# A change to a kernel

A Trainium2 kernel in raw Bass. Each change is traced through the code before it is run; then its result is given, and at the end why.

## The inputs

From the reference program:

~~~python
D_MODEL = 1024
BATCH = 1
SEQ = 1024
DEPTH = 1
DEC_BATCH = 8
DEC_SEQ = 8
PAST_LEN = 8192
PAGE_SIZE = 128
D_MIX = D_MODEL
RG_WIDTH = D_MIX // 2
RG_HEADS = 8
RG_HEAD_DIM = RG_WIDTH // RG_HEADS
CONV_WIDTH = 4
RG_C = 8.0
GLA_WIDTH = D_MIX - RG_WIDTH
GLA_HEADS = 4
GLA_DV = GLA_WIDTH // GLA_HEADS
GLA_DK = GLA_DV // 2
GLA_KEY_WIDTH = GLA_HEADS * GLA_DK
GLA_GATE_RANK = 16
GLA_GATE_NORMALIZER = 16.0
GLA_CHUNK = 32
D_FF = 2816
N_MEM = 256
XA_HEADS = 4
XA_HEAD_DIM = D_MODEL // XA_HEADS
EPS = 1e-6
OFF_RG_X = 0
OFF_RG_Y = OFF_RG_X + RG_WIDTH
OFF_Q = OFF_RG_Y + RG_WIDTH
OFF_K = OFF_Q + GLA_KEY_WIDTH
OFF_V = OFF_K + GLA_KEY_WIDTH
OFF_G = OFF_V + GLA_WIDTH
OFF_A = OFF_G + GLA_WIDTH
D_IN = OFF_A + GLA_GATE_RANK
kernel_name = "hymba_rglru_gla_macaron_memxattn_step"
~~~

The reference program's inputs, by name, type and shape:

~~~text
x_prompt: float32 [1, 1024, 1024]
x_sample: float32 [8, 8, 1024]
cache_mem_k: float32 [8, 256, 4, 256]
cache_mem_v: float32 [8, 256, 4, 256]
state_conv: float32 [8, 3, 512]
state_rglru: float32 [8, 512]
state_gla: float32 [8, 4, 64, 128]
mem_prompt: float32 [1, 256, 1024]
ffn1_norm: float32 [1024]
ffn1_w_gate: float32 [1024, 2816]
ffn1_w_up: float32 [1024, 2816]
ffn1_w_down: float32 [2816, 1024]
mix_norm: float32 [1024]
w_in: float32 [1024, 2576]
conv_w: float32 [4, 512]
conv_b: float32 [512]
rg_w_a: float32 [8, 64, 64]
rg_b_a: float32 [8, 64]
rg_w_x: float32 [8, 64, 64]
rg_b_x: float32 [8, 64]
rg_lambda: float32 [512]
rg_out_norm: float32 [512]
gla_w_a2: float32 [16, 256]
gla_b_a2: float32 [256]
gla_out_norm: float32 [128]
w_out: float32 [1024, 1024]
xattn_norm: float32 [1024]
mem_norm: float32 [1024]
w_cq: float32 [1024, 1024]
w_ck: float32 [1024, 1024]
w_cv: float32 [1024, 1024]
w_co: float32 [1024, 1024]
ffn2_norm: float32 [1024]
ffn2_w_gate: float32 [1024, 2816]
ffn2_w_up: float32 [1024, 2816]
ffn2_w_down: float32 [2816, 1024]
final_norm: float32 [1024]
~~~

## The kernel

This version passes the check below. Parts that the changes do not touch are left out, as marked.

~~~python
from contextlib import ExitStack
import concourse.bass as bass
from concourse import mybir
P = 128
D = 1024
KT = D // P
FF = 2816
FT = FF // P
SEQ, NSEQ, TS = 1024, 8, 8
SAMPLE = NSEQ * TS
TOK = SEQ + SAMPLE
MEM = 256
HEADS = 4
RANK = 16
# ... lines 15 to 17 left out
NS = [384, 384, 320]
NMAX = 384
# ... lines 20 to 35 left out
ITS = FT // 2
FFN_TILES = 6 * ITS
STAGE_TILES = {"rg": (0, 8), "gla": (8, 12), "out": (20, 8), "memk": (28, 8), "memv": (36, 8), "cq": (44, 8), "co": (52, 8)}
STAGES = [("rg", 0), ("gla", 0), ("rg", 1), ("out", 0), ("gla", 1), ("rg", 2), ("out", 1), ("gla", 2),
          ("memk", 0), ("memv", 0), ("out", 2), ("cq", 0), ("co", 0), ("cq", 1), ("co", 1), ("cq", 2), ("co", 2)]
FIRST = {}
_t = 0
for _s in STAGES:
    FIRST[_s] = _t
# ... lines 45 to 50 stand in the diff
    def __init__(self, kind, n, groups, rows, N, outs):
        self.kind, self.n, self.groups, self.rows, self.N, self.outs = kind, n, groups, rows, N, outs
        self.T = (N + P - 1) // P
NORMS = {}
AFTER_XA = [("xan", 1), ("xan", 2), ("ffn2", 0)]
def _norm(kind, n):
# ... lines 57 to 67 left out
    before = list(NORMS.values())
# ... lines 69 to 77 left out
TURN = {}
# ... lines 79 to 162 left out
def program(nc, a, out):
# ... lines 164 to 166 left out
    with ctx:
        def at(name, shape, offset, dtype=F32):
            offset = (offset + 31) // 32 * 32
            size = 4
            for s in shape[1:]:
                size *= s
            assert offset + size <= end, (name, offset + size - end)
            return nc.alloc_sbuf_tensor_at(name, shape, dtype, offset=offset), offset + size
        x, o = at("x", [P, KT, TOK], base)
        sq, o = at("sq", [P, 4, NMAX], o)
        cst, o = at("cst", [P, NC_A], o)
        vec, o = at("vec", [P, NV], o)
# ... lines 179 to 189 stand in the diff
            a_hi[n], o = at(f"a_hi{n}", [P, KT, NS[n]], o, F32R)
            a_lo[n], o = at(f"a_lo{n}", [P, KT, NS[n]], o, F32R)
        h_hi, h_lo = [None] * 2, [None] * 2
        frow, _ = at("frow", [P, 4, TOK], o)
# ... lines 194 to 197 left out
        sq_b, _ = at("sq_b", [P, 4, NMAX], o - 4 * 2 * NMAX)
# ... lines 199 to 203 left out
        S, _ = at("S", [P, 8, 2, P], hole_hi)
        qm, q = at("qm", [P, 2, KT, SAMPLE], hole_hi)
        pt0, _ = at("pt0", [P, 2 * HEADS, P], q)
        cmix, q = at("cmix", [P, NCONST - NC_A], hole_lo)
        pt1, _ = at("pt1", [P, 2 * HEADS, P], q)
# ... lines 209 to 213 left out
        pr, _ = at("pr", [P, 2, HEADS, MEM], hole_raw)
        assert q <= operands
        o = operands
        xn_hi, o = at("xn_hi", [P, KT, NMAX], o, F32R)
        xn_lo, o2 = at("xn_lo", [P, KT, NMAX], o, F32R)
# ... lines 219 to 221 left out
        s0_b, _ = at("s0_b", [P, 2, 2, P], q)
        I, _ = at("I", [P, 4, NMAX], o + 4 * 4 * NMAX)
        o = o2
        mo_lo, o2 = at("mo_lo", [P, KT, NMAX], o, F32R)
        s0_a, _ = at("s0_a", [P, NSEQ - 2, 2, P], o)
        Z, q = at("Z", [P, 2, NMAX], o)
        E_, _ = at("E_", [P, 2, NMAX], q)
        T_, _ = at("T_", [P, 4, NMAX], o + 4 * 4 * NMAX)
        osb, _ = at("osb", [P, 4, NMAX], o + 4 * 4 * NMAX)
        qa, _ = at("qa", [P, KT, NMAX], o)
# ... lines 232 to 237 left out
        memx, _ = at("memx", [P, KT, MEM], o2)
# ... lines 239 to 243 left out
        w_al_hi, o = at("w_al_hi", [P, KT, RANK], o, F32R)
# ... lines 245 to 254 left out
        R, o = at("R", [P, 4, NMAX], o)
# ... lines 256 to 266 left out
        def sem(name):
            return ctx.enter_context(nc.semaphore(name))
        raw_in = [sem(f"raw_in{k}") for k in range(6)]
        x_in = [sem(f"x_in{n}") for n in range(3)]
        const_in, mix_in, mem_in, state_in, s0_in = [sem(k) for k in ("const_in", "mix_in", "mem_in", "state_in", "s0_in")]
# ... lines 272 to 277 stand in the diff
        squared, summed, sq_used = sem("squared"), sem("summed"), sem("sq_used")
        scaled, normed = sem("scaled"), sem("normed")
        bank_full = [sem(f"bank_full{b}") for b in range(8)]
        bank_free = [sem(f"bank_free{b}") for b in range(8)]
        dve_chain, act_chain = sem("dve_chain"), sem("act_chain")
        lam_done, wal_done = sem("lam_done"), sem("wal_done")
        taps_in, taps_out = sem("taps_in"), sem("taps_out")
        conv_done, mult_ready, rg_out = sem("conv_done"), sem("mult_ready"), sem("rg_out")
        decay_done, root_mult, y_done = sem("decay_done"), sem("root_mult"), sem("y_done")
        soft_done, eneg_done, edb_done, silug_done = [sem(k) for k in ("soft_done", "eneg_done", "edb_done", "silug_done")]
        b_out, db_out, qk_out = sem("b_out"), sem("db_out"), sem("qk_out")
        max_done, pr_done, ohi_done = sem("max_done"), sem("pr_done"), sem("ohi_done")
        qm_done, ss_done, sv_done = sem("qm_done"), sem("ss_done"), sem("sv_done")
# ... lines 291 to 293 left out
        def fill_wait(eng, *key):
            b, used, _ = TURN[key]
            if used:
                eng.wait_ge(bank_free[b], used)
        def full_wait(eng, *key):
            b, _, filled = TURN[key]
# ... lines 300 to 304 left out
        def read_wait(eng, *key):
            b, used, _ = TURN[key]
# ... lines 307 to 318 left out
        GATE_UP_STEPS = 6 * ITS
        DOWNS = 3 * KT * ITS
        def wait_source(eng, kind, n):
            if kind == "ffn1":
                eng.wait_ge(x_in[n], 16)
            elif kind == "mix":
                eng.wait_ge(x_added, DOWNS - 3 * KT + KT * (n + 1))
# ... lines 326 to 335 left out
            elif kind == "ffn2":
                eng.wait_ge(evicted, FIRST["co", n] + 8)
            elif kind == "fin":
                eng.wait_ge(x_added, 2 * DOWNS - 3 * KT + KT * (n + 1))
        def squares(kind, q):
            return sq_b if kind == "fin" and q else sq
        def rows_apart(kind, n):
            return kind in ("ffn1", "fin") or kind == "ffn2" and n > 0
        @block.sync
        def _(sp):
            def load_x(n):
                sp.dma_start(x[:, :, tokens(n)], a["x"].rearrange("(k p) t -> p k t", p=P)[:, :, tokens(n)]).then_inc(x_in[n], 16)
# ... lines 348 to 368 stand in the diff
                        sp.wait_ge(ss_done, i - 2)
                    elif i - 3 == NSEQ - 1:
                        full_wait(sp, "sc", 2, 2, 1)
                    else:
# ... lines 373 to 381 stand in the diff
                    sp.dma_start(cmix[:, :], a["consts"][:, NC_A:NCONST]).then_inc(mix_in, 16)
                    sp.dma_start(bd[:, :, :], a["gates"]).then_inc(mix_in, 16)
                    sp.dma_start(w_a2[:, :], a["w_a2"]).then_inc(mix_in, 16)
# ... lines 385 to 396 stand in the diff
                    read_wait(sp, "kv", 2, 1, 3)
                    sp.dma_start(out["s_s"][:, 0:NSEQ - 2], s0_a[:, :, :, :]).then_inc(states_stored, 16)
                    sp.dma_start(out["s_s"][:, NSEQ - 2:NSEQ], s0_b[:, :, :, :]).then_inc(states_stored, 16)
                    sp.dma_start(out["s_p"], S[:, (SEQ // CH) % 8, :, :]).then_inc(states_stored, 16)
                if t == FIRST["out", 2] + 3:
                    sp.wait_ge(evicted, FIRST["memv", 0] + 8)
                    sp.dma_start(out["mem_k"], kmem[:, :, :]).then_inc(stored, 16)
                    sp.dma_start(out["mem_v"], vmem[:, :, :]).then_inc(stored, 16)
# ... lines 405 to 413 stand in the diff
                    if h == 0:
                        sp.wait_ge(normed, p.out0 + 1)
                    else:
                        read_wait(sp, "rb", "fin", n, 0)
                    sp.dma_start(out["y"].rearrange("(k p) t -> p k t", p=P)[:, 4 * h:4 * h + 4, tokens(n)], yb[:, 4 * h:4 * h + 4, tokens(n)])\
                      .then_inc(y_stored, 16)
            sp.wait_ge(y_stored, 16 * 6)
        @block.gpsimd
        def _(pool):
            def low(slot_, count):
# ... lines 424 to 444 stand in the diff
            def link(ins):
                chain[0] += 1
                ins.then_inc(act_chain, 1)
                act.wait_ge(act_chain, chain[0])
            def prep(slot_, uses):
                act.wait_ge(raw_in[slot_], 16 * uses)
                nc.scalar.activation(w_hi_sb[:, slot_, :], raw[:, slot_, :], ACT.Copy).then_inc(w_hi, 1)
            mix_uses = MIX_TILES // RING
# ... lines 453 to 463 stand in the diff
                    if q == 0:
                        wait_source(act, kind, n)
                        before = [k for k, v in NORMS.items() if v.index == p.index - 1]
                        if before and not rows_apart(*before[0]):
                            act.wait_ge(normed, p.out0)
                    if kind == "fin":
                        act.wait_ge(sq_used, p.sq0 + q - 1)
                        act.wait_ge(hid_done, 2 * GATE_UP_STEPS)
                    elif p.sq0 + q:
                        act.wait_ge(sq_used, p.sq0 + q)
                    nc.scalar.activation(squares(kind, q)[:, :, 0:p.N], norm_source(kind, n, q), ACT.Square).then_inc(squared, 1)
            def norm_root(kind, n):
                p = NORMS[kind, n]
                act.wait_ge(sq_used, p.sq0 + p.quads)
                m = p.groups * p.T
                if p.index >= 2:
                    act.wait_ge(scaled, p.index - 1)
                ins = nc.scalar.activation(st[:, p.index % 2, 0, 0:m], bank("st", kind, n)[:, 0:m], ACT.Sqrt, bias=vec[:, V_EPS:V_EPS + 1],
                                           scale=1.0 / (P * p.rows))
                release(ins, "st", kind, n)
            def norm(kind, n):
                norm_squares(kind, n)
                norm_root(kind, n)
            def ffn(f):
                kinds = (("ffn1", "mix"), ("ffn2", "fin"))[f]
                def step(q0, s, first):
                    _, n = ffn_step(first, s)
                    act.wait_ge(gu_done, f * GATE_UP_STEPS + q0 + s + 1)
                    if f or not first or s >= 2:
                        act.wait_ge(h_done, f * GATE_UP_STEPS + q0 + s - 1)
                    N = NS[n]
                    nc.scalar.activation(sil[:, s % 2, 0:N], ps[:, 4 + 2 * (s % 2), 0:N], ACT.Silu).then_inc(silu_done, 1)
                def body(it, first, last):
                    q0 = 6 * it
                    if first:
                        if f == 0:
# ... lines 500 to 507 stand in the diff
                        norm_root(kinds[0], 1)
                    step(q0, 0, first)
# ... lines 510 to 541 stand in the diff
                    body(it, False, False)
                body(ITS - 1, False, True)
            act.wait_ge(const_in, 32)
            ffn(0)
# ... lines 546 to 557 stand in the diff
                N = NS[n]
                if j in (4, 5):
                    if j == 4:
                        act.wait_ge(wal_done, 2)
# ... lines 562 to 596 left out
            def gla_gate(n):
                N = NS[n]
                act.wait_ge(evicted, FIRST["gla", n] + 12)
# ... lines 600 to 617 left out
            def states():
                act.wait_ge(rg_out, 3)
                act.wait_ge(taps_out, 2)
                act.dma_start(memx[:, :, :], a["mem"].rearrange("(k p) t -> p k t", p=P)).then_inc(mem_in, 16)
# ... lines 622 to 624 left out
                act.dma_start(out["conv_p"], taps_p[:, :, :]).then_inc(stored, 16)
                act.dma_start(out["conv_s"], taps_s[:, :, :, :]).then_inc(stored, 16)
# ... lines 627 to 633 stand in the diff
                        rg_act(n, j)
                    if j == 4:
# ... lines 636 to 639 left out
                    if j == 8 and n < 2:
                        norm_squares("mix", n + 1, (1,))
                if n < 2:
                    norm_root("mix", n + 1)
                gla_keys(n, 0)
                if n == 2:
                    states()
# ... lines 647 to 699 stand in the diff
                act.wait_ge(max_done, i + 1)
                if i >= 2:
                    full_wait(act, "pt", (i - 2) // TT, (i - 2) % TT, 1)
                for h in range(HEADS):
                    ins = nc.scalar.activation(pr[0:w, i % 2, h, :], bank("sc", n, t, h // 2)[0:w, (h % 2) * MEM:(h % 2 + 1) * MEM], ACT.Exp,
# ... lines 705 to 714 left out
            def out_hi(n, t):
                w = P if NPROMPT[n] > t * P else SAMPLE
                if w == P:
                    for q in range(2):
                        full_wait(act, "pv", n, t, q)
                        nc.scalar.activation(mo_hi[:, 4 * q:4 * q + 4, t * P:t * P + P],
                                             bank("pv", n, t, q)[:, :].rearrange("p (a i) -> p a i", a=4), ACT.Copy).then_inc(ohi_done, 1)
                    return
                for q in range(2):
                    full_wait(act, "pv", n, t, q)
                    ins = nc.scalar.activation(pr[0:SAMPLE, (TT * n + t) % 2, 2 * q:2 * q + 2, :],
                                               bank("pv", n, t, q)[0:SAMPLE, :].rearrange("p (a i) -> p a i", a=2), ACT.Copy)
                    release(ins, "pv", n, t, q)
                full_wait(act, "ot", 2)
                nc.scalar.activation(mo_hi[:, :, t * P:t * P + w], bank("ot", 2)[:, 0:8 * w].rearrange("p (a i) -> p a i", a=8), ACT.Copy)\
# ... lines 730 to 742 stand in the diff
                softmax(n, 2)
                probs_copy(n, 1)
                out_hi(n, 0)
# ... lines 746 to 755 stand in the diff
        @block.vector
        def _(dve):
# ... lines 758 to 782 left out
            def norm_rows(kind, n, between=None):
# ... lines 784 to 787 left out
                for half in range(p.groups * p.rows // 4):
                    for r in range(4):
                        row = 4 * half + r
# ... lines 791 to 809 left out
                    src = rowbuf
# ... lines 811 to 814 left out
                    if kind == "rgo":
                        hi, lo = mo_hi[:, 0:4, 0:N], mo_lo[:, 0:4, 0:N]
                    elif kind == "glo":
                        hi, lo = mo_hi[:, 4:8, 0:N], mo_lo[:, 4:8, 0:N]
                    elif kind in ("ffn1", "ffn2"):
                        hi, lo = a_hi[n][:, rows, :], a_lo[n][:, rows, :]
                    else:
                        hi, lo = xn_hi[:, rows, 0:N], xn_lo[:, rows, 0:N]
                    link(nc.vector.tensor_copy(hi, src))
                    nc.vector.tensor_tensor(lo, src, hi.bitcast(F32), ALU.subtract).then_inc(normed, 1)
                    dve.wait_ge(normed, p.out0 + half + 1)
                    if between and half == 0:
                        between()
            def norm_wait_free(kind, n):
                if kind == "mix" and n == 0:
                    dve.wait_ge(gu_done, GATE_UP_STEPS)
                if kind == "mix" and n:
                    dve.wait_ge(tile_done, FIRST["gla", n - 1] + 12)
                if kind == "mem":
                    dve.wait_ge(tile_done, FIRST["gla", 2] + 12)
                if kind == "rgo" and n == 2:
                    dve.wait_ge(states_stored, 16 * 3)
                if kind == "xan":
                    if n == 0:
                        dve.wait_ge(tile_done, FIRST["memv", 0] + 8)
                    else:
                        dve.wait_ge(tile_done, FIRST["cq", n - 1] + 8)
                if kind == "ffn2" and n == 0:
                    dve.wait_ge(tile_done, FIRST["cq", 2] + 8)
            def norm(kind, n):
                norm_head(kind, n)
                norm_wait_free(kind, n)
                norm_rows(kind, n)
            def ffn(f):
                G, X, Q = f * GATE_UP_STEPS, f * DOWNS, 3 * KT
                kinds = (("ffn1", "mix"), ("ffn2", "fin"))[f]
                def body(it, first, last=False):
                    q0 = 6 * it
                    for s in range(6):
# ... lines 854 to 867 left out
                        dve.wait_ge(silu_done, G + q0 + s + 1)
                        if f or not first or s >= 2:
                            dve.wait_ge(hid_done, G + q0 + s - 1)
                        nc.vector.tensor_tensor(hf[:, s % 2, 0:N], sil[:, s % 2, 0:N], ps[:, b + 1, 0:N], ALU.mult).then_inc(h_done, 1)
                        if f or not first:
                            dve.wait_ge(down_done, X + Q * it - Q + KT * (n + 1))
                        dve.wait_ge(h_done, G + q0 + s + 1)
                        nc.vector.tensor_copy(h_hi[ft][:, tokens(n)], hf[:, s % 2, 0:N]).then_inc(hhi_done, 1)
                        dve.wait_ge(hhi_done, G + q0 + s + 1)
                        nc.vector.tensor_tensor(h_lo[ft][:, tokens(n)], hf[:, s % 2, 0:N], h_hi[ft][:, tokens(n)].bitcast(F32), ALU.subtract)\
                          .then_inc(hid_done, 1)
                    for n in range(3):
                        def add(m):
                            d = X + Q * it + KT * n + m
                            dve.wait_ge(down_done, d + 1)
# ... lines 883 to 897 left out
                body(0, True)
                with dve.Fori(1, ITS - 1) as it:
# ... lines 900 to 918 stand in the diff
                    if j < 4:
                        np_ = NPROMPT[n]
                        if n == 2:
                            nc.vector.tensor_copy(xs[:, j, :, 3:3 + TS], ps[:, t % RING, np_:N].rearrange("p (b t) -> p b t", t=TS))
                        ins = nc.vector.tensor_copy(xbuf[:, j, 3:3 + np_], ps[:, t % RING, 0:np_])
# ... lines 924 to 935 left out
            def evict_values(n):
                t = FIRST["gla", n]
                dve.wait_ge(tile_done, t + 4)
# ... lines 939 to 944 left out
            def rg_conv(n):
                np_, N = NPROMPT[n], NS[n]
                dve.wait_ge(evicted, FIRST["rg", n] + 4)
# ... lines 948 to 995 left out
            def low_rank(n):
                N = NS[n]
                full_wait(dve, "low", n)
                ins = nc.vector.tensor_copy(al[:, 0:N], bank("low", n)[0:RANK, 0:N])
# ... lines 1000 to 1022 left out
            def gla_scaled(n):
# ... lines 1024 to 1026 left out
                dve.wait_ge(evicted, FIRST["gla", n] + 8)
# ... lines 1028 to 1073 left out
            dve.wait_ge(down_done, DOWNS)
# ... lines 1075 to 1080 left out
            dve.wait_ge(wal_done, 1)
            nc.vector.tensor_tensor(w_al_lo[:, :, :], R[:, 0, 0:KT * RANK].rearrange("p (k r) -> p k r", k=KT),
                                    w_al_hi[:, :, :].bitcast(F32), ALU.subtract).then_inc(wal_done, 1)
# ... lines 1084 to 1092 left out
            link(nc.vector.tensor_scalar(rgc[:, 4, :], vec[:, V_LAM:V_LAM + 4], -1.0, 0.0, ALU.mult, ALU.max))
            link(nc.vector.tensor_tensor(rgc[:, 3, :], rgc[:, 3, :], rgc[:, 4, :], ALU.add))
            link(nc.vector.tensor_scalar(rgc[:, 5, :], rgc[:, 3, :], 8.0, None, ALU.mult))
# ... lines 1096 to 1103 stand in the diff
                    evict("gla", n, j)
                    if n < 2 and j in (5, 10):
                        norm_sum("mix", n + 1, j // 10)
# ... lines 1107 to 1113 left out
                if n < 2:
                    norm_wait_free("mix", n + 1)
# ... lines 1116 to 1118 left out
                    norm_rows("mix", n + 1, first_half_of_tile_1)
# ... lines 1120 to 1135 left out
                else:
# ... lines 1137 to 1140 left out
                    norm_wait_free("mem", 0)
# ... lines 1142 to 1154 left out
                    for j in range(5, 8):
                        evict("memk", 0, j)
                    norm_head("glo", n)
# ... lines 1158 to 1165 stand in the diff
                        ins.then_inc(evicted, 4)
                    norm_sum("xan", 0, 0)
                for j in range(8 if n < 2 else 4):
# ... lines 1169 to 1207 left out
            def sample_queries(lo, hi):
                if lo == 0:
                    dve.wait_ge(evicted, FIRST["cq", 2] + 8)
# ... lines 1211 to 1218 left out
            norm_wait_free("xan", 0)
# ... lines 1220 to 1222 left out
            for n in range(3):
                beside = AFTER_XA[n]
# ... lines 1225 to 1242 left out
                norm_wait_free(*beside)
# ... lines 1244 to 1248 left out
            dve.wait_ge(evicted, MIX_TILES)
# ... lines 1250 to 1255 left out
        def _(pe):
# ... lines 1257 to 1276 left out
            def norm_spread(kind, n):
                p = NORMS[kind, n]
                if kind == "mix" and n:
                    pe.wait_ge(evicted, FIRST["gla", n - 1] + 12)
# ... lines 1281 to 1289 left out
            def norm(kind, n):
                norm_stats(kind, n)
# ... lines 1292 to 1298 stand in the diff
                        ft, n = ffn_step(first, s)
                        if first and s == 0 and f == 0:
                            norm("ffn1", 0)
                        if first and s in (0, 2):
                            norm_stats(kinds[0], n + 1, (0,))
                        if first and ft == 0:
                            pe.wait_ge(normed, NORMS[kinds[0], n].out0 + 1)
                        if n == 0:
                            pe.wait_ge(w_lo, T0 + 6 * it + 2 * ft + 2)
                        if f or not first or s >= 2:
                            pe.wait_ge(h_done, G + 6 * it + s - 1)
                        for u in range(2):
                            w = 2 * ft + u
                            for k in range(KT):
                                if first and ft == 0 and u == 0 and k == 4:
                                    pe.wait_ge(normed, NORMS[kinds[0], n].out0 + 2)
                                c = slice(k * P, k * P + P)
                                ins = split_mm(ps[:, 4 + 2 * (s % 2) + u, 0:NS[n]], w_hi_sb[:, w, c], w_lo_sb[:, w, c],
                                               a_hi[n][:, k, :], a_lo[n][:, k, :], k == 0, k == KT - 1)
                            if u:
                                ins.then_inc(gu_done, 1)
                            if first and s in (0, 2) and u == 0:
                                norm_stats(kinds[0], n + 1, (1,))
                            if first and s in (0, 2) and u:
                                norm_spread(kinds[0], n + 1)
                    pe.wait_ge(w_lo, T0 + 6 * it + 6)
                    for n in range(3):
                        pe.wait_ge(hid_done, G + 6 * it + (2 * n + 2 if first else 3 + n + 1))
                        for m in range(KT):
                            if last and n == 1 and m == 4:
                                pe.wait_ge(h_done, G + GATE_UP_STEPS)
                                norm_stats(kinds[1], 0, (0,))
                            if last and n == 2 and m == 4:
                                norm_spread(kinds[1], 0)
                            if f or not first or KT * n + m >= 4:
                                pe.wait_ge(x_added, X + Q * it + KT * n + m - 3)
                            c = slice(m * P, m * P + P)
                            for ft in range(2):
                                ins = split_mm(ps[:, m % 4, 0:NS[n]], w_hi_sb[:, 4 + ft, c], w_lo_sb[:, 4 + ft, c],
                                               h_hi[ft][:, tokens(n)], h_lo[ft][:, tokens(n)], ft == 0, ft == 1)
                            ins.then_inc(down_done, 1)
                        if last and n == 1:
                            norm_stats(kinds[1], 0, (1,))
                body(0, True)
# ... lines 1343 to 1350 stand in the diff
                    if norm_of and k in (0, 4):
                        pe.wait_ge(normed, NORMS[norm_of].out0 + k // 4 + 1)
                    c = slice(k * P, k * P + P)
                    ins = split_mm(ps[:, k4, 0:N], w_hi_sb[:, k4, c], w_lo_sb[:, k4, c], hi[:, k, 0:N], lo[:, k, 0:N],
                                   k == 0, k == KT - 1)
                ins.then_inc(tile_done, 1)
# ... lines 1357 to 1371 stand in the diff
                        for i in range((N + P - 1) // P):
                            r = slice(i * P, min(N, i * P + P))
                            w = r.stop - r.start
                            nc.tensor.matmul(ps[0:w, i, :], hi[:, k, r], w_hi_sb[:, k4, c], start=(k == 0), stop=False)
                            nc.tensor.matmul(ps[0:w, i, :], lo[:, k, r], w_hi_sb[:, k4, c], start=False, stop=False)
                            ins = nc.tensor.matmul(ps[0:w, i, :], hi[:, k, r], w_lo_sb[:, k4, c], start=False, stop=(k == KT - 1))
                    ins.then_inc(tile_done, 1)
# ... lines 1379 to 1384 left out
            def low_rank(n):
                N = NS[n]
                if n == 0:
                    pe.wait_ge(wal_done, 2)
                fill_wait(pe, "low", n)
# ... lines 1390 to 1393 left out
            def decay_logits(n):
                N = NS[n]
                read_wait(pe, "low", n)
# ... lines 1397 to 1414 left out
                        ins = nc.tensor.matmul(bank("at", n, t, e)[0:w, p * w:p * w + w], qk[rows, 2 + p, cols], qk[rows, p, cols],
                                               start=True, stop=True)
# ... lines 1417 to 1431 left out
            def gla_b(n, t):
# ... lines 1433 to 1448 left out
                for p in range(2):
                    for at_, width, state in parts:
                        last = p == 1 and at_ + width == w
# ... lines 1452 to 1471 left out
            pe.wait_ge(x_added, DOWNS)
            tiles(FIRST["rg", 0], 2, xn_hi, xn_lo, NS[0], ("mix", 0))
            for n in range(3):
                low_rank(n)
                token_tiles(FIRST["gla", n], xn_hi, xn_lo, NS[n])
                decay_logits(n)
                gates(n)
                tiles(FIRST["gla", n] + 4, 1, xn_hi, xn_lo, NS[n])
                if n < 2:
                    norm_stats("mix", n + 1, (0,))
                tiles(FIRST["gla", n] + 8, 1, xn_hi, xn_lo, NS[n])
                if n < 2:
                    norm_stats("mix", n + 1, (1,))
                    norm_spread("mix", n + 1)
                gla_a(n, 0)
                gla_a(n, 1)
                if n == 2:
                    pe.wait_ge(evicted, FIRST["gla", 2] + 12)
                    norm_stats("mem", 0, (0,))
# ... lines 1491 to 1497 stand in the diff
                    norm_stats("rgo", n)
                    gla_b(n, 1)
# ... lines 1500 to 1509 left out
                else:
                    norm_stats("mem", 0, (1,))
                    gla_a(n, 2)
# ... lines 1513 to 1519 stand in the diff
                    gla_sample_kv(0, 4)
                    memk_tile(2)
# ... lines 1522 to 1542 left out
            def scores(n, t):
                i = TT * n + t
                if t == 0:
                    pe.wait_ge(evicted, FIRST["cq", n] + 8)
# ... lines 1547 to 1623 left out
            for n in range(3):
                beside = AFTER_XA[n]
                tiles(FIRST["cq", n], 1, xn_hi, xn_lo, NS[n], ("xan", n))
                norm_stats(*beside, (0,))
                tiles(FIRST["cq", n] + 4, 1, xn_hi, xn_lo, NS[n])
# ... lines 1629 to 1650 left out
                    tiles(FIRST["co", n], 2, mo_hi, mo_lo, NS[n])
                else:
                    tiles(FIRST["co", n], 2, mo_hi, mo_lo, NS[n])
# ... lines 1654 to 1659 left out
def kernel(**inputs):
# ... lines 1661 to 1673 left out
    rg, q, k, v, g, low = np.split(w_in, [1024, 1280, 1536, 2048, 2560], axis=1)
    mix_tiles = np.concatenate([tiles(rg), wide(v), tiles(q), tiles(k), tiles(g), tiles(i["w_out"]), tiles(i["w_ck"]), wide(i["w_cv"]),
# ... lines 1676 to 1733 left out
~~~

## The check

Each version is built for the chip and then run in the instruction-level simulator with its race detector on. The run must end, and the outputs must be finite and agree with the reference within bounds. A version can fail by a data race, a semaphore race, a deadlock, NaN or inf, wrong values, a read of memory that it has not written, or a refusal by the build. The simulator fills memory that was never written with NaN and refuses most reads of bytes that still belong to an earlier tile.

## Change 1, to the kernel above

~~~diff
--- before.py
+++ after.py
@@ -45,6 +45,9 @@
     _t += STAGE_TILES[_s[0]][1]
 MIX_TILES = _t
 RING = 4
+ROWS = sum(v[1] for v in STAGE_TILES.values())
+STAGED = ROWS // (ITS - 1)
+assert STAGED * (ITS - 1) == ROWS and STAGED == 6
 def ffn_step(first, s):
     return (s % 2, s // 2) if first else (s // 3, s % 3)
 class Norm:
@@ -179,11 +182,14 @@
         rgc, o = at("rgc", [P, 8, 4], o)
         st, o = at("st", [P, 2, 2, 12], o)
         o = (o + 63) // 64 * 64
-        w_hi_sb, o = at("w_hi_sb", [P, 6, 1024], o, F32R)
-        ffn_lo = o
-        w_lo_sb, o = at("w_lo_sb", [P, 6, 1024], o, F32R)
-        raw, o = at("raw", [P, 6, 1024], o)
-        operands = o
+        w_sb, ffn_end = at("w_sb", [P, 2, 6, 1024], o, F32R)
+        w_raw, _ = at("w_raw", [P, 2, 6, 1024], o)
+        w_hi_sb, w_lo_sb, raw = w_sb[:, 0], w_sb[:, 1], w_raw[:, 1]
+        ffn_lo = o + 6 * 4096
+        st_w, _ = at("st_w", [P, 3, 2, 1024], ffn_end, F32R)
+        st_raw, operands = at("st_raw", [P, 3, 2, 1024], ffn_end)
+        o = operands
+        split = nc.dram_tensor("split", [ROWS, P, 2, 1024], F32, kind="Internal").ap()
         yb, _ = at("yb", [P, KT, TOK], operands)
         a_hi, a_lo = [None] * 3, [None] * 3
         for n in range(3):
@@ -272,6 +278,8 @@
         kc_in = [sem(f"kc_in{k}") for k in range(3)]
         stored, states_stored, y_stored = sem("stored"), sem("states_stored"), sem("y_stored")
         w_hi, w_lo = sem("w_hi"), sem("w_lo")
+        stage_in, stage_out = [sem(f"stage_in{k}") for k in range(3)], [sem(f"stage_out{k}") for k in range(3)]
+        stage_hi, stage_lo = sem("stage_hi"), sem("stage_lo")
         gu_done, silu_done, h_done, hhi_done, hid_done = [sem(k) for k in ("gu_done", "silu_done", "h_done", "hhi_done", "hid_done")]
         down_done, x_added = sem("down_done"), sem("x_added")
         tile_done, evicted = sem("tile_done"), sem("evicted")
@@ -348,21 +356,54 @@
             load_x(0)
             sp.dma_start(cst[:, :], a["consts"][:, 0:NC_A]).then_inc(const_in, 16)
             sp.dma_start(vec[:, 0:NV], a["vectors"]).then_inc(const_in, 16)
-            def ffn_loads(f, it, first):
+            def ffn_load(f, it, k):
                 src = [a[f"ffn{f + 1}_{w}"] for w in ("gate", "up", "gate", "up", "down", "down")]
+                half = (0, 0, 1, 1, 0, 1)[k]
+                sp.dma_start(raw[:, k, :], src[k][bass.ds(2 * it + half, 1), :, :].rearrange("a p n -> p (a n)")).then_inc(raw_in[k], 16)
+            def stage_load(it, j):
+                if not (isinstance(it, int) and it == 0 and j < 3):
+                    sp.wait_ge(stage_out[j % 3], 16 * (2 * it + j // 3))
+                sp.dma_start(st_raw[:, j % 3, 1, :], a["mix_tiles"][bass.ds(STAGED * it + j, 1), :, :].rearrange("a p n -> p (a n)"))\
+                  .then_inc(stage_in[j % 3], 16)
+            def stage_store(it, j):
+                sp.wait_ge(stage_lo, STAGED * it + j + 1)
+                sp.dma_start(split[bass.ds(STAGED * it + j, 1), :, :, :].rearrange("a p h n -> p (a h) n"), st_w[:, j % 3, :, :].bitcast(F32))\
+                  .then_inc(stage_out[j % 3], 16)
+            def ffn_loads(f):
+                G, X = f * GATE_UP_STEPS, f * DOWNS
                 for k in range(6):
-                    if not first:
-                        sp.wait_ge(w_lo, f * (FFN_TILES + MIX_TILES) + 6 * it + k - 5)
-                    elif f and k < RING:
-                        sp.wait_ge(w_lo, FFN_TILES + MIX_TILES - RING + k + 1)
+                    if f and k < RING:
+                        sp.wait_ge(tile_done, MIX_TILES - RING + k + 1)
                     elif f and k == RING:
                         sp.wait_ge(evicted, MIX_TILES)
                         sp.wait_ge(stored, 16 * 5)
                     elif k in (2, 4):
                         load_x(k // 2)
-                    half = (0, 0, 1, 1, 0, 1)[k]
-                    sp.dma_start(raw[:, k, :], src[k][bass.ds(2 * it + half, 1), :, :].rearrange("a p n -> p (a n)"))\
-                      .then_inc(raw_in[k], 16)
+                    ffn_load(f, 0, k)
+                def body(it, first):
+                    if f == 0:
+                        for j in range(3):
+                            stage_load(it, j)
+                    sp.wait_ge(gu_done, G + 6 * it + (5 if first else 3))
+                    ffn_load(f, it + 1, 0)
+                    ffn_load(f, it + 1, 1)
+                    if f == 0:
+                        for j in range(3):
+                            stage_store(it, j)
+                        for j in range(3, 6):
+                            stage_load(it, j)
+                    sp.wait_ge(gu_done, G + 6 * it + 6)
+                    ffn_load(f, it + 1, 2)
+                    ffn_load(f, it + 1, 3)
+                    if f == 0:
+                        for j in range(3, 6):
+                            stage_store(it, j)
+                    sp.wait_ge(down_done, X + 3 * KT * (it + 1))
+                    ffn_load(f, it + 1, 4)
+                    ffn_load(f, it + 1, 5)
+                body(0, True)
+                with sp.Fori(1, ITS - 1) as it:
+                    body(it, False)
             def cache_loads():
                 for i in range(3, 2 * NSEQ):
                     if i - 3 < NSEQ - 1:
@@ -373,9 +414,9 @@
                         sp.wait_ge(sv_done, i - 2 - NSEQ)
                     src = a["cache_k"][i, :, :] if i < NSEQ else a["cache_v"][i - NSEQ, :, :]
                     sp.dma_start(kc[:, i % 3, :], src).then_inc(kc_in[i % 3], 16)
-            ffn_loads(0, 0, True)
-            with sp.Fori(1, ITS) as it:
-                ffn_loads(0, it, False)
+            ffn_loads(0)
+            for k in range(3):
+                sp.wait_ge(stage_out[k], 16 * 2 * (ITS - 1))
             for t in range(MIX_TILES):
                 if t == 4:
                     sp.wait_ge(down_done, DOWNS)
@@ -385,12 +426,15 @@
                     sp.dma_start(h0[:, :, :], a["h0"]).then_inc(mix_in, 16)
                     sp.dma_start(R[:, 0, 0:KT * RANK], a["w_alow"]).then_inc(mix_in, 16)
                     sp.dma_start(taps_s[:, :, :, :], a["conv0"]).then_inc(state_in, 16)
-                if t == FIRST["co", 2] + 6:
+                if t == FIRST["co", 2] + 4:
                     cache_loads()
                 stage = max((s for s in STAGES if FIRST[s] <= t), key=lambda s: FIRST[s])
                 row = STAGE_TILES[stage[0]][0] + t - FIRST[stage]
-                sp.wait_ge(w_lo, FFN_TILES + t - RING + 1 if t >= RING else FFN_TILES - 6 + t + 1)
-                sp.dma_start(raw[:, t % RING, :], a["mix_tiles"][row, :, :]).then_inc(raw_in[t % RING], 16)
+                if t < RING:
+                    sp.wait_ge(gu_done, GATE_UP_STEPS)
+                else:
+                    sp.wait_ge(tile_done, t - RING + 1)
+                sp.dma_start(w_sb[:, :, t % RING, :].bitcast(F32), split[row, :, :, :]).then_inc(raw_in[t % RING], 16)
                 if t == FIRST["memk", 0] + 7:
                     for b in range(NSEQ):
                         read_wait(sp, "kvs", b)
@@ -405,9 +449,7 @@
                 if t == FIRST["cq", 2]:
                     for i in range(3):
                         sp.dma_start(kc[:, i, :], a["cache_k"][i, :, :]).then_inc(kc_in[i], 16)
-            ffn_loads(1, 0, True)
-            with sp.Fori(1, ITS) as it:
-                ffn_loads(1, it, False)
+            ffn_loads(1)
             for n in range(3):
                 p = NORMS["fin", n]
                 for h in range(2):
@@ -424,21 +466,35 @@
                 pool.wait_ge(w_hi, count)
                 nc.gpsimd.tensor_tensor(w_lo_sb[:, slot_, :], raw[:, slot_, :], w_hi_sb[:, slot_, :].bitcast(F32), ALU.subtract)\
                   .then_inc(w_lo, 1)
-            with pool.Fori(0, ITS) as it:
-                for k in range(6):
-                    low(k, 6 * it + k + 1)
-            for k in range(3):
-                low(k, FFN_TILES + k + 1)
+            def stage_low(it, j):
+                pool.wait_ge(stage_hi, STAGED * it + j + 1)
+                nc.gpsimd.tensor_tensor(st_w[:, j % 3, 1, :], st_raw[:, j % 3, 1, :], st_w[:, j % 3, 0, :].bitcast(F32), ALU.subtract)\
+                  .then_inc(stage_lo, 1)
+            def ffn(f):
+                before = f * FFN_TILES
+                for k in range(4):
+                    low(k, before + k + 1)
+                with pool.Fori(0, ITS - 1) as it:
+                    low(4, before + 6 * it + 5)
+                    low(5, before + 6 * it + 6)
+                    if f == 0:
+                        for j in range(3):
+                            stage_low(it, j)
+                    for k in range(4):
+                        low(k, before + 6 * it + 7 + k)
+                    if f == 0:
+                        for j in range(3, 6):
+                            stage_low(it, j)
+                low(4, before + 6 * ITS - 1)
+                low(5, before + 6 * ITS)
+            ffn(0)
             pool.wait_ge(state_in, 16)
             nc.gpsimd.tensor_copy(xs[:, :, :, 0:3], taps_s[:, :, :, :]).then_inc(taps_in, 1)
             pool.wait_ge(taps_in, 1)
             pool.wait_ge(evicted, FIRST["rg", 2] + 4)
             nc.gpsimd.tensor_copy(taps_s[:, :, :, :], xs[:, :, :, TS:TS + 3]).then_inc(taps_out, 1)
             nc.gpsimd.tensor_copy(taps_p[:, :, :], xbuf[:, :, NPROMPT[2]:NPROMPT[2] + 3]).then_inc(taps_out, 1)
-            pool.wait_ge(w_lo, FFN_TILES + MIX_TILES)
-            with pool.Fori(0, ITS) as it:
-                for k in range(6):
-                    low(k, FFN_TILES + MIX_TILES + 6 * it + k + 1)
+            ffn(1)
         @block.scalar
         def _(act):
             chain = [0]
@@ -453,11 +509,9 @@
             def ffn_prep(f, it, k):
                 before = f * (ITS + (mix_uses if k < RING else 0))
                 prep(k, before + it + 1)
-            def mix_prep(t):
-                if t < MIX_TILES:
-                    if t >= RING:
-                        act.wait_ge(tile_done, t - RING + 1)
-                    prep(t % RING, ITS + t // RING + 1)
+            def stage_prep(it, j):
+                act.wait_ge(stage_in[j % 3], 16 * (2 * it + j // 3 + 1))
+                nc.scalar.activation(st_w[:, j % 3, 0, :], st_raw[:, j % 3, 1, :], ACT.Copy).then_inc(stage_hi, 1)
             def norm_squares(kind, n, quads=(0, 1)):
                 p = NORMS[kind, n]
                 for q in quads[:p.quads]:
@@ -500,8 +554,6 @@
                             norm("ffn1", 0)
                             norm_squares("ffn1", 1, (0,))
                         for k in range(4):
-                            if f:
-                                act.wait_ge(tile_done, MIX_TILES - RING + k + 1)
                             ffn_prep(f, 0, k)
                             if k == (3 if f else 1):
                                 norm_squares(kinds[0], 1, (1,))
@@ -510,32 +562,30 @@
                     if first:
                         norm_squares(kinds[0], 2, (0,))
                     for k in (4, 5):
-                        if not first:
-                            act.wait_ge(down_done, f * DOWNS + 3 * KT * it)
                         ffn_prep(f, it, k)
                         if first and k == 5:
                             norm_squares(kinds[0], 2, (1,))
                             norm_root(kinds[0], 2)
                         step(q0, k - 3, first)
+                    if f == 0 and not last:
+                        for j in range(3):
+                            stage_prep(it, j)
                     step(q0, 3, first)
                     if not (first or last):
-                        act.wait_ge(gu_done, f * GATE_UP_STEPS + q0 + 3)
                         ffn_prep(f, it + 1, 0)
                     step(q0, 4, first)
                     if not last:
                         if first:
-                            act.wait_ge(gu_done, f * GATE_UP_STEPS + q0 + 5)
                             ffn_prep(f, it + 1, 0)
                         ffn_prep(f, it + 1, 1)
                     step(q0, 5, first)
                     if not last:
-                        act.wait_ge(gu_done, f * GATE_UP_STEPS + q0 + 6)
                         ffn_prep(f, it + 1, 2)
                         ffn_prep(f, it + 1, 3)
+                        if f == 0:
+                            for j in range(3, 6):
+                                stage_prep(it, j)
                     else:
-                        if f == 0:
-                            for t in range(3):
-                                mix_prep(t)
                         norm(kinds[1], 0)
                 body(0, True, False)
                 with act.Fori(1, ITS - 1) as it:
@@ -546,12 +596,8 @@
             lam = vec[:, V_LAM:V_LAM + 4]
             link(nc.scalar.activation(rgc[:, 0, :], lam, ACT.Abs))
             nc.scalar.activation(rgc[:, 1, :], rgc[:, 0, :], ACT.Exp, scale=-1.0).then_inc(lam_done, 1)
-            for t in range(8):
-                mix_prep(FIRST["rg", 0] + t + 3)
-                if t == 4:
-                    act.wait_ge(mix_in, 16 * 5)
-                    nc.scalar.activation(w_al_hi[:, :, :], R[:, 0, 0:KT * RANK].rearrange("p (k r) -> p k r", k=KT), ACT.Copy)\
-                      .then_inc(wal_done, 1)
+            act.wait_ge(mix_in, 16 * 5)
+            nc.scalar.activation(w_al_hi[:, :, :], R[:, 0, 0:KT * RANK].rearrange("p (k r) -> p k r", k=KT), ACT.Copy).then_inc(wal_done, 1)
             act.wait_ge(lam_done, 2)
             nc.scalar.activation(rgc[:, 3, :], rgc[:, 2, :], ACT.Ln).then_inc(lam_done, 1)
             def rg_act(n, j):
@@ -627,7 +673,6 @@
                 act.dma_start(out["h"], hlast[:, :, :]).then_inc(stored, 16)
             for n in range(3):
                 for j in range(12):
-                    mix_prep(FIRST["gla", n] + j + 3)
                     if j == 3 and n < 2:
                         norm_squares("mix", n + 1, (0,))
                     if j != 5:
@@ -647,53 +692,27 @@
                 gla_keys(n, 1)
                 gla_gate(n)
                 if n < 2:
-                    tile = FIRST["rg", n + 1] + 3
-                    mix_prep(tile)
                     gla_outs(n, 0)
                     norm_squares("rgo", n)
-                    mix_prep(tile + 1)
                     gla_keys(n, 2)
-                    mix_prep(tile + 2)
                     gla_outs(n, 1)
                     norm_root("rgo", n)
-                    mix_prep(tile + 3)
                     gla_outs(n, 2)
-                    mix_prep(tile + 4)
                     norm_squares("glo", n)
-                    mix_prep(tile + 5)
                     norm_root("glo", n)
-                    mix_prep(tile + 6)
-                    mix_prep(tile + 7)
                 else:
-                    tile = FIRST["memk", 0] + 3
-                    mix_prep(tile)
                     norm_squares("mem", 0, (0,))
                     gla_outs(n, 0)
                     norm_squares("mem", 0, (1,))
                     gla_keys(n, 2)
                     norm_root("mem", 0)
                     gla_outs(n, 1)
-                    mix_prep(tile + 1)
                     gla_outs(n, 2)
-                    mix_prep(tile + 2)
-                    mix_prep(tile + 3)
                     norm_squares("rgo", n)
-                    mix_prep(tile + 4)
                     norm_root("rgo", n)
-                    mix_prep(tile + 5)
-                    mix_prep(tile + 6)
                     norm_squares("glo", n)
-                    mix_prep(tile + 7)
                     norm_root("glo", n)
-                    for j in range(8, 16):
-                        mix_prep(tile + j)
-                    norm_squares("xan", 0, (0,))
-                for j in range(8):
-                    mix_prep(FIRST["out", n] + j + 3)
-                    if n == 2 and j == 1:
-                        norm_squares("xan", 0, (1,))
-                    if n == 2 and j == 4:
-                        norm_root("xan", 0)
+                    norm("xan", 0)
             def softmax(n, t):
                 w = P if NPROMPT[n] > t * P else SAMPLE
                 i = TT * n + t
@@ -730,13 +749,7 @@
                   .then_inc(ohi_done, 1)
             for n in range(3):
                 beside = AFTER_XA[n]
-                for j in range(8):
-                    mix_prep(FIRST["cq", n] + j + 3)
-                    if j == 1:
-                        norm_squares(*beside, (0,))
-                    if j == 5:
-                        norm_squares(*beside, (1,))
-                norm_root(*beside)
+                norm(*beside)
                 softmax(n, 0)
                 softmax(n, 1)
                 probs_copy(n, 0)
@@ -746,10 +759,7 @@
                 probs_copy(n, 2)
                 out_hi(n, 1)
                 out_hi(n, 2)
-                for j in range(8):
-                    mix_prep(FIRST["co", n] + j + 3)
-                    if n == 2 and j == 3:
-                        norm_squares("ffn2", 1, (0,))
+            norm_squares("ffn2", 1, (0,))
             ffn(1)
             norm("fin", 1)
             norm("fin", 2)
@@ -900,19 +910,9 @@
                     body(it, False)
                 body(ITS - 1, False, True)
             ffn(0)
-            def mix_low(t):
-                if t >= MIX_TILES:
-                    return
-                k = t % RING
-                dve.wait_ge(w_hi, FFN_TILES + t + 1)
-                if t == 3:
-                    dve.wait_ge(w_lo, FFN_TILES + 3)
-                nc.vector.tensor_tensor(w_lo_sb[:, k, :], raw[:, k, :], w_hi_sb[:, k, :].bitcast(F32), ALU.subtract).then_inc(w_lo, 1)
             def evict(kind, n, j):
                 t = FIRST[kind, n] + j
                 N = NS[n]
-                if not (kind == "gla" and j < 4):
-                    mix_low(t + 3)
                 dve.wait_ge(tile_done, t + 1)
                 src = ps[:, t % RING, 0:N]
                 if kind == "rg":
@@ -1096,8 +1096,6 @@
             nc.vector.tensor_scalar(rgc[:, 6, :], rgc[:, 3, :], -8.0, None, ALU.mult).then_inc(lam_done, 1)
             for n in range(3):
                 low_rank(n)
-                for j in range(3, 7):
-                    mix_low(FIRST["gla", n] + j)
                 evict_values(n)
                 z_vec(n)
                 for j in range(4, 12):
@@ -1158,8 +1156,6 @@
                     norm_rows("glo", n)
                     for half in range(2):
                         t = FIRST["memv", 0] + 4 * half
-                        for j in range(3, 7):
-                            mix_low(t + j)
                         dve.wait_ge(tile_done, t + 4)
                         for i in range(2):
                             ins = nc.vector.tensor_copy(vmem[:, i, 512 * half:512 * half + 512], ps[:, i, :])
@@ -1292,7 +1288,7 @@
                 norm_spread(kind, n)
             def ffn(f):
                 kinds = (("ffn1", "mix"), ("ffn2", "fin"))[f]
-                T0 = f * (FFN_TILES + MIX_TILES)
+                T0 = f * FFN_TILES
                 G, X, Q = f * GATE_UP_STEPS, f * DOWNS, 3 * KT
                 def body(it, first, last=False):
                     for s in range(6):
@@ -1343,8 +1339,10 @@
                 with pe.Fori(1, ITS - 1) as it:
                     body(it, False)
                 body(ITS - 1, False, True)
-            def tile(t, k4, hi, lo, N, norm_of=None):
-                pe.wait_ge(w_lo, t + FFN_TILES + 1)
+            def weights_wait(k4, group):
+                pe.wait_ge(raw_in[k4], 16 * (ITS + group + 1))
+            def tile(t, k4, group, hi, lo, N, norm_of=None):
+                weights_wait(k4, group)
                 if not (isinstance(t, int) and t < 4):
                     pe.wait_ge(evicted, t - 3)
                 for k in range(KT):
@@ -1357,15 +1355,15 @@
             def tiles(first, groups, hi, lo, N, norm_of=None):
                 if first < 4 or groups == 1:
                     for t in range(first, first + RING * groups):
-                        tile(t, t % RING, hi, lo, N, norm_of if t == first else None)
+                        tile(t, t % RING, t // RING, hi, lo, N, norm_of if t == first else None)
                 else:
                     with pe.Fori(0, groups) as g:
                         for k4 in range(RING):
-                            tile(first + RING * g + k4, k4, hi, lo, N)
+                            tile(first + RING * g + k4, k4, first // RING + g, hi, lo, N)
             def token_tiles(first, hi, lo, N):
                 pe.wait_ge(evicted, first)
                 for k4 in range(4):
-                    pe.wait_ge(w_lo, FFN_TILES + first + k4 + 1)
+                    weights_wait(k4, first // RING)
                     for kk in range(2):
                         k = 2 * k4 + kk
                         c = slice(kk * 512, kk * 512 + 512)
@@ -1491,7 +1489,7 @@
                 gla_b(n, 0)
                 if n < 2:
                     def rg_tile(j):
-                        tile(FIRST["rg", n + 1] + j, j % RING, xn_hi, xn_lo, NS[n + 1], None if j else ("mix", n + 1))
+                        tile(FIRST["rg", n + 1] + j, j % RING, (FIRST["rg", n + 1] + j) // RING, xn_hi, xn_lo, NS[n + 1], None if j else ("mix", n + 1))
                     rg_tile(0)
                     gla_a(n, 2)
                     rg_tile(1)
@@ -1513,7 +1511,7 @@
                     norm_spread("mem", 0)
                     gla_b(n, 1)
                     def memk_tile(j):
-                        tile(FIRST["memk", 0] + j, j % RING, xn_hi, xn_lo, MEM, None if j else ("mem", 0))
+                        tile(FIRST["memk", 0] + j, j % RING, (FIRST["memk", 0] + j) // RING, xn_hi, xn_lo, MEM, None if j else ("mem", 0))
                     memk_tile(0)
                     gla_b(n, 2)
                     memk_tile(1)
~~~

### Trace

1. Hunks in order.
 - Constants: ROWS, STAGED.
 - Layout: `w_sb` holds hi and lo. `raw` is `w_raw[:, 1]`, the same bytes as `w_lo_sb`. `st_w`/`st_raw` share 24 KiB after it. New DRAM `split`.
 - Semaphores stage_in[3], stage_out[3], stage_hi, stage_lo.
 - SP: FFN loads paced by gu_done/down_done, staging loads and stores, mix loads from `split`, `cache_loads` at co2+4.
 - Pool: reordered `low`, new `stage_low`.
 - Activation: `mix_prep` and direct waits removed, `stage_prep` added.
 - Vector: `mix_low` removed.
 - PE: `T0`, `weights_wait` on raw_in, a `group` argument.

2. Constants. FT = 22, ITS = 11, FFN_TILES = 66, ROWS = 8+12+8+8+8+8+8 = 60, STAGED = 60//10 = 6, so the assert holds. MIX_TILES = 24+36+24+8+8+24+24 = 148, which is 37 uses per ring slot. Every FIRST value (0, 8, 20, 28, 36, 48, 56, 64, 76, 84, 92, 100, ...) is a multiple of 4, so t % RING and t // RING give slot and group exactly.

3. Space. Before: 3 × 24576 bytes. Now `w_sb` takes 49152 and `st_w` 24576, so `operands` stays put and `ffn_lo` keeps its address. The lines defining the holes are left out; with ffn_lo and operands unmoved, there is no printed sign that they shift. If hole_raw is the last 8 KiB before operands, it coincides with st_w slot 2.

4. Does the FFN load overwrite low weights still in use? `raw` is now w_lo. In the first trip ft 0 is at s = 0, 2, 4, so slots 0 and 1 are free at gu_done 5; later ft 0 is s = 0..2, so 3. SP waits `G + 6 * it + (5 if first else 3)`. Slots 2,3 wait for 6, slots 4,5 for `X + 3 * KT * (it + 1)`. Trip 9 loads it = 10, the last. PE passed w_lo before those matmuls, so pool and Activation reads are also behind. Closed.

5. Activation lost its gu_done, down_done and tile_done waits in prep. `act.wait_ge(raw_in[slot_], 16 * uses)` follows SP's wait on the same counts, so overwriting w_hi is ordered through the DMA. For f = 1, uses = 11+37+it+1 on slots 0..3; SP makes 11 FFN loads, 37 mix loads, then these. Slots 4,5 use 11+it+1. Counts agree, with one load in flight per slot semaphore.

6. Pool order against w_hi. Activation emits 0,1,2,3, then 4,5,0',1',2',3' per trip. Pool waits k+1, 6it+5, 6it+6, 6it+7+k, then 65 and 66. The second half adds 66, and nothing increments w_hi or w_lo during the mix in the printed code. `T0 = f * FFN_TILES` matches. The subtraction is elementwise in place at identical addresses, so no element is read after its own overwrite.

7. Staging slots. Trip 0: j = 0..2 load freely; j = 3 waits stage_out[0] >= 16; trip 1, j = 0 waits 32; trip 9, j = 5 waits 16*19 = 304. Activation waits 16*(2it + j//3 + 1). Stores wait stage_lo 6it+j+1, up to 60. A reload follows the full store, which follows both the pool and Activation accesses. Two stores per slot over 10 trips give 320, the value awaited before the mix. That orders DRAM `split` writes before its reads on completion semaphores, as the Trainium skill's DMA page requires rather than queue order.

8. Deadlock among SP, Activation and pool? In a middle trip SP issues stage loads 0..2, waits gu_done +3, loads 0,1, then waits stage_lo for 0..2. Activation reaches `stage_prep` 0..2 after step 2, before any prep for it+1. Pool reaches `stage_low` after low 4 and 5, whose preps precede that. Then stores finish, loads 3..5 go, SP waits gu_done +6, loads 2,3; Activation preps 2,3 then stages 3..5; pool lows 0..3 then 3..5. In trip 0 the wait is 5, and Activation preps slot 0 only after step 4. The last trip has no staging on any engine. No cycle.

9. Mix loads. t < 4 waits gu_done 66, the end of all uses of slots 0..3. Later t waits tile_done t-3, meaning tile t-4 has been read. PE waits 16*(11+group+1): tile 0 needs 192, and raw_in[0] is at 176 before its mix load. Tile 147: 16*48 = 768. The destination `w_sb[:, :, t % RING, :]` keeps partitions in dim 0 and its later steps stay in the partition. The F32 bitcast avoids a cast, which an SP-issued DMA could not do. The bits stored were already rounded by writes into F32R `st_w`. A builder rule on how F32R operands get their rounding is not stated by the Trainium skill.

10. `cache_loads` before co2+4: loading co2+4 needs tile_done co2+1, while co tiles follow the sample attention, which needs the caches. Co2+0..3 need only cq2 tiles. The move therefore keeps SP clear of a cycle. At memk+7, SP has already issued all eight memk tiles before waiting on kvs, as many as before. At t = 4, five mix_in DMAs give 80, what Activation awaits.

11. Removed waits as hidden orders? `out_hi` writes mo_hi after pv fills, and PE issues pv(n+1) after co(n) tiles; matmuls complete in program order, so old reads are behind. `pr` follows scores, which wait evicted cq. Norms of `xan`/`ffn2` keep their source and sq_used waits. memx keeps rg_out and taps_out.

12. Second FFN: slot k waits tile_done 145+k, slot 4 waits evicted 148 and stored. Raw slot 4 now lands where cmix and pt1 sit; evicted 148 puts their mix uses behind. This agrees with the intended hole handover.

13. Does a mix-phase write into the st_w slot 2 bytes meet the last staging store? SP awaits stage_out 320 before any mix load, and PE tiles and evictions follow those loads. Vector code just after `dve.wait_ge(down_done, DOWNS)` is left out, so an early write there cannot be examined.

14. Weighing: no fault was found. The riskiest access is the low subtraction and reload on shared raw/w_lo bytes, closed by SP's gu_done/down_done waits and by raw_in in `prep`. Remaining doubt lies in left-out waits on w_lo, the hole contents and F32R build rules. The forecast is a pass.

Verdict before the run: it passes the check (chance of passing: 73 in 100).

### Result

The version passed the check. It also gave the right result on a Trainium2 chip.

## Why change 1 passed

A near version deadlocked:

~~~text
DeadlockException: Deadlock detected!
simulate(): machine quiescent with 5 timeline(s) still parked — deadlock:
  Core 0: PL waits for an instruction of its own.
  The program has branches, so an instruction said to be still to come may never run.
  Core 0: PL is stuck at I-788 (EventSemaphore, just before kernel.py:467): w_lo (Sem121) is 66 and must be >= 214. PL I-789 (TensorTensor, kernel.py:467) would add 1, but comes 1 instruction after this wait, on the same engine; 11 more instructions would add to it.
[cut]
~~~

From that version to this one:

~~~diff
--- before.py
+++ after.py
@@ -495,5 +495,4 @@
             nc.gpsimd.tensor_copy(taps_s[:, :, :, :], xs[:, :, :, TS:TS + 3]).then_inc(taps_out, 1)
             nc.gpsimd.tensor_copy(taps_p[:, :, :], xbuf[:, :, NPROMPT[2]:NPROMPT[2] + 3]).then_inc(taps_out, 1)
-            pool.wait_ge(w_lo, FFN_TILES + MIX_TILES)
             ffn(1)
         @block.scalar
~~~

The change splits the mix weights during the first FFN instead, where Pool's `stage_low` counts on `stage_lo`, and reads them back from `split`, so `w_lo` loses 148 mix increments. After `ffn(0)` it stands at 66, from Pool's `low` calls alone. Every count on `w_lo` in the second FFN must drop accordingly, as `T0 = f * FFN_TILES` does on PE. `w_hi` loses the same 148 with `mix_prep`, hence `before = f * FFN_TILES` on Pool; the counts on `raw_in` keep their mix loads.

The near version kept `pool.wait_ge(w_lo, FFN_TILES + MIX_TILES)`, that is 66 + 148 = 214. Its message gives the same figures: Pool parked with `w_lo` at 66, needing 214, before I-789, a TensorTensor that would itself add 1. Only Pool increments `w_lo` in the printed code, and the rest of its increments follow that wait. Even all of `ffn(1)` would reach only 132.

Removing the wait loses no needed order. `low` first waits `w_hi` at 67. Activation reaches that only after `raw_in[0]` reaches 16 * 49, and SP issues that load only after tile_done 145. PE has by then read the slot's last mix weights.

The deciding rule, that a wait must be met by increments not placed behind it on its own engine, is shown by the message and the code. The version without that wait also gave the right result on the chip.

The trace in hindsight. The forecast was right. Step 6 decided it: nothing increments `w_hi` or `w_lo` during the mix in the printed code, Pool's two halves add 66 each, and `T0 = f * FFN_TILES` agrees. It did not name the deleted Pool wait for 214, nor say what now orders Pool's first `low` of the second FFN; steps 5 and 12 supply that through `raw_in` and tile_done 145+k. Steps 3, 11, 12 and 13 rested partly on left-out lines (hole addresses, mo_hi and pr reuse, early Vector writes). The pass raises no refusal over the F32R bitcasts and no race over those holes in the simulated run, and the chip result agrees in values.

To carry over. When a stage that incremented a shared counting semaphore is removed, recompute every later threshold on it, including a bare wait at a phase boundary, and confirm that another chain still orders the buffer reuse that the wait covered.
